# A change to a kernel

A Trainium2 kernel in raw Bass. Each change is traced through the code before it is run; then its result is given, and at the end why.

## The inputs

From the reference program:

~~~python
D_MODEL = 1024
BATCH = 1
SEQ = 512
DEPTH = 1
ATT_GROUPS = ((128, 1), (512, 4), (2048, 16))
N_ATT_GROUPS = 3
ATT_HEADS_PER_GROUP = 4
ATT_HEAD_DIM = 128
N_ATT_HEADS = N_ATT_GROUPS * ATT_HEADS_PER_GROUP
ATT_GROUP_WIDTH = ATT_HEADS_PER_GROUP * ATT_HEAD_DIM
ATT_BLOCK = 128
ML_HEADS = 8
ML_QK_DIM = 64
ML_V_DIM = 128
ML_QK_WIDTH = ML_HEADS * ML_QK_DIM
ML_V_WIDTH = ML_HEADS * ML_V_DIM
ML_CHUNK = 64
CONV_WIDTH = 4
D_FF = 4 * D_MODEL
N_BUCKETS = 32
MAX_DISTANCE = 2048
N_BRANCHES = 2
EPS = 1e-6
IN_SPLITS = (
    N_ATT_GROUPS * ATT_GROUP_WIDTH,
    N_ATT_GROUPS * ATT_GROUP_WIDTH,
    N_ATT_GROUPS * ATT_GROUP_WIDTH,
    ML_QK_WIDTH,
    ML_QK_WIDTH,
    ML_V_WIDTH,
    ML_V_WIDTH,
    ML_HEADS,
    ML_HEADS,
    N_BRANCHES * D_MODEL,
)
D_IN = sum(IN_SPLITS)
kernel_name = 'hybrid_dilated_attn_mlstm_block'
_drawn_inputs = setup_inputs
def setup_inputs(seed: int = 0) -> dict:
    key = jax.random.key(seed)
    ks = jax.random.split(key, 20)
    f32 = jnp.float32
    def w(k, shape, fan_in, gain=1.0):
        return jax.random.normal(k, shape, f32) * (gain * fan_in ** -0.5)
    def gain_vec(k, shape):
        return 1.0 + 0.02 * jax.random.normal(k, shape, f32)
    gate_bias_offset = jnp.stack([jnp.zeros((ML_HEADS,), f32),
                                  jnp.linspace(3.0, 6.0, ML_HEADS, dtype=f32)])
    return {
        'x': jax.random.normal(ks[0], (BATCH, SEQ, D_MODEL), f32),
        'c': jax.random.normal(ks[1], (BATCH, D_MODEL), f32),
        'w_ada': w(ks[2], (DEPTH, D_MODEL, 6 * D_MODEL), D_MODEL, 0.5),
        'b_ada': 0.02 * jax.random.normal(ks[3], (DEPTH, 6 * D_MODEL), f32),
        'norm1_g': gain_vec(ks[4], (DEPTH, D_MODEL)),
        'norm2_g': gain_vec(ks[5], (DEPTH, D_MODEL)),
        'w_in': w(ks[6], (DEPTH, D_MODEL, D_IN), D_MODEL),
        'b_if': gate_bias_offset + 0.1 * jax.random.normal(ks[7], (DEPTH, 2, ML_HEADS), f32),
        'conv_w': w(ks[8], (DEPTH, CONV_WIDTH, 2 * ML_QK_WIDTH), CONV_WIDTH),
        'conv_b': 0.02 * jax.random.normal(ks[9], (DEPTH, 2 * ML_QK_WIDTH), f32),
        'q_norm_g': gain_vec(ks[10], (DEPTH, ATT_HEAD_DIM)),
        'k_norm_g': gain_vec(ks[11], (DEPTH, ATT_HEAD_DIM)),
        'rel_bias': 0.5 * jax.random.normal(ks[12], (N_BUCKETS, N_ATT_HEADS), f32),
        'mlstm_norm_g': gain_vec(ks[13], (DEPTH, ML_V_WIDTH)),
        'w_att_out': w(ks[14], (DEPTH, ATT_GROUP_WIDTH, D_MODEL), ATT_GROUP_WIDTH),
        'w_ml_out': w(ks[15], (DEPTH, ML_V_WIDTH, D_MODEL), ML_V_WIDTH),
        'w_out': w(ks[16], (DEPTH, D_MODEL, D_MODEL), D_MODEL),
        'w_ff1': w(ks[17], (DEPTH, D_MODEL, D_FF), D_MODEL),
        'w_ff2': w(ks[18], (DEPTH, D_FF, D_MODEL), D_FF),
    }
def setup_inputs(seed=0):
    import zlib
    import numpy as np
    out = dict(_drawn_inputs(seed))
    spreads = {}
    factors = {'norm1_g': 8.0,
     'norm2_g': 6.129,
     'conv_b': 64.0,
     'q_norm_g': 8.0,
     'k_norm_g': 8.0,
     'rel_bias': 4.803,
     'mlstm_norm_g': 38.786}
    for name, (base, spread) in spreads.items():
        noise = np.random.default_rng([zlib.crc32(name.encode()), seed]).standard_normal(out[name].shape)
        drawn = base * np.exp(spread * noise) if base else spread * noise
        out[name] = __import__('jax').numpy.asarray(drawn.astype(out[name].dtype))
    for name, factor in factors.items():
        out[name] = (out[name] * factor).astype(out[name].dtype)
    return out
~~~

## The kernel

This version passes the check below. Parts that the changes do not touch are left out, as marked.

~~~python
from contextlib import ExitStack
import math
import numpy as np
import concourse.bass as bass
from concourse import mybir
ALU = mybir.AluOpType
ACT = mybir.ActivationFunctionType
AX = mybir.AxisListType
F32 = mybir.dt.float32
F32R = mybir.dt.float32r
P = 128
KB = 1024
SEQ = 512
D = 1024
DC = D // P
TT = SEQ // P
D_FF = 4 * D
NBUCK = 32
MAXDIST = 2048
GROUPS = ((128, 1), (512, 4), (2048, 16))
NG = 3
AH = 4
DH = 128
MLH = 8
DK = 64
DV = 128
TAPS = 4
# ... lines 28 to 37 left out
TW = (3 * P - 1, 2 * P - 1, 2 * P - 1)
TO = (0, TW[0], TW[0] + TW[1])
TSUM = sum(TW)
U_CONV = 0
U_MO = 8
U_MV = 16
U_ATT = 24
U_YML = 60
U_YATT = 76
U_OUT = 92
# ... lines 48 to 53 stand in the diff
    large = exact + (np.log(d / np.float32(exact)) / np.float32(math.log(MAXDIST / exact))
                     * np.float32(NBUCK - exact)).astype(np.int32)
# ... lines 56 to 66 left out
def block_kernel(nc, x, c, w_ada, b_ada, norm1_g, norm2_g, w_in, b_if, conv_w, conv_b, q_norm_g, k_norm_g,
# ... lines 68 to 70 left out
    def at(name, kb, shape, dt=F32):
        off = base + int(kb * KB)
        assert off + 4 * int(np.prod(shape[1:])) <= limit, name
        return nc.alloc_sbuf_tensor_at(name, shape, dt, offset=off)
    xT = at("xT", 0, [P, DC, SEQ])
    wraw = at("wraw", 16, [P, RING, DC, P])
    whi = at("whi", 32, [P, RING, DC, P], F32R)
    wlo = at("wlo", 48, [P, RING, DC, P], F32R)
    uhi = at("uhi", 64, [P, DC, SEQ], F32R)
    ulo = at("ulo", 80, [P, DC, SEQ], F32R)
# ... lines 81 to 88 stand in the diff
    relb = at("relb", 127.75, [NBUCK + 1, NG * AH])
    xtok = at("xtok", 128, [P, TT, D])
# ... lines 91 to 94 left out
    stage = at("stage", 144, [P, AH, 4 * P])
    n1sq = at("n1sq", 184, [P, 2, SEQ])
# ... lines 97 to 102 stand in the diff
    cacc = at("cacc", 188.0625, [P, 2, SEQ])
    csig = at("csig", 192.0625, [P, SEQ])
    csum = at("csum", 184, [MLH, SEQ])
    frow = at("frow", 156, [NG * AH, TSUM])
    negM = at("negM", 194.125, [32 + MLH, SEQ], F32R)
    EW = (0, 512, 896, 1152, 1280)
    expd = at("expd", 160, [P, TT, SEQ])
    dcl = at("dcl", 168, [P, TT, P])
    wts = at("wts", 170, [P, 2, EW[4]])
    vext = at("vext", 180, [P, 2, TT, DV + 1])
# ... lines 113 to 118 stand in the diff
    sqlo = at("sqlo", 192.125, [P, SEQ], F32R)
    rsb = at("rsb", 136, [P, 2, SEQ])
# ... lines 121 to 133 left out
    mrow = at("mrow", 168, [AH, NG, SEQ])
    lrow = at("lrow", 174, [AH, NG, SEQ])
# ... lines 136 to 151 left out
    CO = 204.25
    ident = at("ident", CO, [P, P])
    ones = at("ones", CO + 0.5, [P, P])
    cols = at("cols", CO + 1, [P, P])
    adac = at("adac", CO + 1.5, [P, 48])
    small = at("small", CO + 1.75, [P, 112])
    eT = at("eT", CO + 2.25, [P, 2, TT, MLH])
    stats = at("stats", CO + 2.5, [P, 2, NG, TT, AH])
# ... lines 160 to 162 left out
    sc = small[:, 0:8]
    scE = small[:, 8:16]
    a1, sh1 = small[:, 16:24], small[:, 24:32]
    a2, sh2 = small[:, 32:40], small[:, 40:48]
    gate1, gate2 = small[:, 48:56], small[:, 56:64]
    qgs = small[:, 64:65]
    emT = small[:, 72:104].rearrange("p (t h) -> p t h", t=TT)
    bif = small[:, 104:105]
# ... lines 171 to 183 stand in the diff
        frow_out, stage_in = sem("frow_out"), sem("stage_in")
        out_done = [sem(f"out{i}_stored") for i in range(2)]
        consts, identity_ok, if_zero = sem("consts_set"), sem("identity_made"), sem("if_zeroed")
        w_hi, w_lo, unit_done = sem("w_hi_ready"), sem("w_lo_ready"), sem("unit_done")
        bank_read = [sem(f"bank{i}_read") for i in range(2)]
        vec_t, vec_c = sem("vec_transposed"), sem("vec_columns")
        silu_e, silu_c = sem("silu_exp"), sem("silu_ready")
        ada_acc, ada_t, ada_ok = sem("ada_accumulated"), sem("ada_transposed"), sem("ada_columns")
# ... lines 192 to 195 left out
                                            sem("e_columns"))
        em_ok = sem("exp_neg_m")
# ... lines 198 to 203 stand in the diff
        nq_ok, nsq, nrr, nrs, hn_ok = sem("nq_copied"), sem("num_squares"), sem("num_var"), sem("num_rstd"), sem("hn_ready")
# ... lines 205 to 208 left out
        pt_mm, pt_ok, pv_mm, o_ok = sem("probs_transposed"), sem("probsT_ready"), sem("pv"), sem("o_copied")
        st_mm, st_ok, md_ok, me_ok, mw_ok = (sem("stats_turned"), sem("stats_rows"), sem("merge_diff"),
# ... lines 211 to 221 left out
        def slab(u):
# ... lines 223 to 245 left out
            return cols_of(w_ff2[0], (j - 8) * P, DC, q * D)
        def kchunks(u):
            return AH if U_YATT <= u < U_OUT and (u - U_YATT) % 2 else DC
# ... lines 249 to 263 stand in the diff
                    sp.wait_ge(w_lo, u - RING + 1)
                src, kc = slab(u)
                sp.dma_start(wraw[:, u % RING, 0:kc, :], src).then_inc(w_in_sem[u % RING], 16)
            for i in range(8):
                ada(i)
                if i == 2:
                    sp.wait_ge(if_zero, 2)
                    sp.dma_start(ifraw[:, :, 0:MLH],
                                 w_in2[:, C_MI:C_MI + MLH].rearrange("(k p) n -> p k n", p=P)).then_inc(if_in, 16)
                    sp.dma_start(ifraw[:, :, 32:32 + MLH],
                                 w_in2[:, C_MF:C_MF + MLH].rearrange("(k p) n -> p k n", p=P)).then_inc(if_in, 16)
            for u in range(RING):
# ... lines 276 to 284 stand in the diff
                    sp.wait_ge(frow_out, 16)
                    sp.wait_ge(if_mm, 1)
                    for g, (w, c0) in enumerate(((2 * P, 0), (P, 2 * P), (P, 3 * P))):
                        src = bass.AP(tensor=f_dram.ap().tensor, offset=g * AH * TSUM + TO[g],
                                      ap=[[1, P], [TSUM, AH], [1, w]])
                        sp.dma_start(stage[:, :, c0:c0 + w], src).then_inc(stage_in, 16)
            out_tok = out[0].rearrange("(t p) d -> p t d", p=P)
            for n in range(DC):
                sp.wait_ge(xo_ok, n + 1)
                sp.dma_start(out_tok[:, :, n * P:(n + 1) * P], obuf[:, n % 2]).then_inc(out_done[n % 2], 16)
            for b in range(2):
                sp.wait_ge(out_done[b], 16 * DC // 2)
        @block.gpsimd
        def _(pool):
            nc.gpsimd.memset(ident[:], 0.0).then_inc(pool_step, 1)
# ... lines 300 to 302 left out
            pool.wait_ge(vec_t, 1)
# ... lines 304 to 316 left out
            for u in range(N_UNITS):
                pool.wait_ge(w_hi, u + 1)
                kc, s = kchunks(u), u % RING
                nc.gpsimd.tensor_tensor(wlo[:, s, 0:kc, :], wraw[:, s, 0:kc, :], whi[:, s, 0:kc, :].bitcast(F32),
                                        ALU.subtract).then_inc(w_lo, 1)
                if U_MV + 4 <= u < U_MV + 4 + MLH:
                    mask(u - U_MV - 4)
                if u == U_FF + RING - 1:
                    pool.wait_ge(r2_ok, 1)
                    for d in range(1, DC, 2):
                        pool.wait_ge(xa_ok, d + 1)
                        nc.gpsimd.tensor_tensor(xa[:, d, :], xa[:, d, :], rs2[:], ALU.mult).then_inc(v_g, 1)
        @block.scalar
        def _(act):
            count = [0]
            def link(ins):
                count[0] += 1
                ins.then_inc(act_step, 1)
                act.wait_ge(act_step, count[0])
            def high(u):
                act.wait_ge(w_in_sem[u % RING], 16 * (u // RING + 1))
                if u >= RING:
                    act.wait_ge(unit_done, u - RING + 1)
                kc, s = kchunks(u), u % RING
                nc.scalar.copy(whi[:, s, 0:kc, :], wraw[:, s, 0:kc, :]).then_inc(w_hi, 1)
# ... lines 342 to 348 stand in the diff
            rows_of(conv_w[0].rearrange("t (a p) -> (t a) p", p=P), K_CW, TAPS * DC)
            rows_of(conv_b.rearrange("b (a p) -> (b a) p", p=P), K_CB, DC)
            rows_of(q_norm_g, K_QG, 1)
            rows_of(k_norm_g, K_KG, 1)
            rows_of(mlstm_norm_g.rearrange("b (a p) -> (b a) p", p=P), K_MG, DC)
            act.dma_start(onehot[:], one_hot).then_inc(oh_in, 16)
            act.wait_ge(if_zero, 1)
            act.dma_start(relb[0:NBUCK, :], rel_bias).then_inc(oh_in, 16)
# ... lines 357 to 364 stand in the diff
                if d >= 2:
# ... lines 366 to 368 left out
            nc.scalar.copy(ifhi[:], ifraw[:]).then_inc(if_hi, 1)
# ... lines 370 to 372 left out
            nc.scalar.activation(n1rs[:], n1rs[:], ACT.Exp, scale=-0.5).then_inc(x_rs, 1)
# ... lines 374 to 383 left out
            def after(u):
                act.wait_ge(unit_done, u + 1)
                if u + RING < N_UNITS:
# ... lines 387 to 398 stand in the diff
            nc.scalar.preload_act_table_set("natural_log_exp_and_others")
            act.wait_ge(eT_ok, 1)
            nc.scalar.activation(emT, eT[:, 1], ACT.Exp).then_inc(em_ok, 1)
            def m_exp(h):
# ... lines 403 to 405 left out
                nc.scalar.activation(diagonal, dcl[:], ACT.Exp).then_inc(ex_dg, 1)
# ... lines 407 to 410 left out
            def m_high(h):
                act.wait_ge(hg_ok, h + 1)
                nc.scalar.copy(hhi[:, h, :], hg[:]).then_inc(h_hi, 1)
            def m_norm(h):
# ... lines 415 to 421 left out
                nc.scalar.activation(nv, nv, ACT.Exp, scale=-0.5).then_inc(nrs, 1)
            for h in range(MLH):
# ... lines 424 to 427 left out
                nc.scalar.copy(mvT[:], G(u)).then_inc(bank_read[u % 2], 1)
                m_exp(h)
                if h >= 2:
# ... lines 431 to 436 stand in the diff
                act.wait_ge(mx_ok, j + 1)
                for t in range(TT):
# ... lines 439 to 443 left out
            def o_copy(j):
# ... lines 445 to 447 left out
                nc.scalar.copy(outT[:, j, :].rearrange("p (s r) -> p s r", r=dil),
                               ps[:, 7, :].rearrange("p (r s) -> p s r", r=dil)).then_inc(o_ok, 1)
            def rstd(n):
# ... lines 451 to 454 left out
                nc.scalar.activation(rsb[:, n % 2, :], rsb[:, n % 2, :], ACT.Exp, scale=-0.5).then_inc(qk_rs, 1)
# ... lines 456 to 511 left out
            for n in range(DC):
# ... lines 513 to 516 left out
                dst = sq2[:, n % 2, :] if n else sqacc[:]
# ... lines 518 to 524 left out
            for q in range(4):
# ... lines 526 to 534 left out
                for j in range(8):
                    after(U_FF + 16 * q + 8 + j)
                    if q == 3 and j >= 1:
# ... lines 538 to 541 left out
                        nc.scalar.copy(obuf[:, n % 2], ps[:, 4 + n % 2, :].rearrange("p (t d) -> p t d", t=TT)).then_inc(
# ... lines 543 to 545 left out
            nc.scalar.copy(obuf[:, 1], ps[:, 5, :].rearrange("p (t d) -> p t d", t=TT)).then_inc(xo_ok, 1)
        @block.vector
        def _(dve):
            count = [0]
            V = nc.vector
            def link(ins):
                count[0] += 1
                ins.then_inc(dve_step, 1)
                dve.wait_ge(dve_step, count[0])
            G = lambda u: ps[:, u % 2, :]
            V.memset(relb[32:33, :], 1.0).then_inc(if_zero, 1)
            V.memset(ifraw[:], 0.0).then_inc(if_zero, 1)
            V.memset(ones[:], 1.0).then_inc(consts, 1)
            V.memset(selr[:].bitcast(F32), 0.0)
            dve.wait_ge(consts, 1)
            link(V.tensor_copy(onesr[:], ones[:]))
            dve.wait_ge(identity_ok, 1)
            V.tensor_copy(selr[0:MLH, :], ident[0:MLH, 0:MLH])
# ... lines 564 to 594 stand in the diff
            V.scalar_tensor_tensor(out=a1, in0=adac[:, 8:16], scalar=1.0, in1=cols[:, K_N1:K_N1 + DC],
                                   op0=ALU.add, op1=ALU.mult).then_inc(ada_ok, 1)
            dve.wait_ge(ada_ok, 1)
            for d in range(DC):
# ... lines 599 to 604 left out
                V.tensor_tensor(ulo[:, d, :], n1t[:, d % 2, :], uhi[:, d, :].bitcast(F32), ALU.subtract).then_inc(
# ... lines 606 to 610 left out
            V.scalar_tensor_tensor(out=az, in0=z, scalar=-1.0, in1=z, op0=ALU.mult, op1=ALU.max).then_inc(lf_a, 1)
# ... lines 612 to 618 left out
            link(V.tensor_tensor_scan(rows[0:8, 1, :], rows[0:8, 2, :], rows[0:8, 0, :], 0.0, ALU.mult, ALU.max))
            link(V.scalar_tensor_tensor(out=rows[0:8, 2, :], in0=csum[:], scalar=-1.0, in1=rows[0:8, 1, :],
                                        op0=ALU.mult, op1=ALU.subtract))
            link(V.memset(negM[:].bitcast(F32), 0.0))
# ... lines 623 to 636 stand in the diff
                                     cols[:, K_CB + u:K_CB + u + 1], ALU.mult, ALU.add))
                for t in range(TAPS - 1):
                    ins = V.scalar_tensor_tensor(out=cacc[:, u % 2, :], in0=cpad[:, u % 2, t:t + SEQ], scalar=cw(t),
                                                 in1=cacc[:, u % 2, :], op0=ALU.mult, op1=ALU.add)
                    if t < TAPS - 2:
                        link(ins)
                ins.then_inc(cv_acc, 1)
                if u >= 1:
                    silu_mul(u - 1)
                if u == 1:
                    dve.wait_ge(eT_t, 1)
                    V.tensor_copy(eT[:], ps[:, 3, 0:64].rearrange("p (a t h) -> p a t h", a=2, t=TT)).then_inc(eT_ok, 1)
            silu_mul(7)
            for u in range(U_MO, U_MV):
                if u == U_MO:
# ... lines 652 to 655 left out
                    for b in range(4):
# ... lines 657 to 671 stand in the diff
                if h >= 1:
                    dve.wait_ge(h_hi, h)
                    dve.wait_ge(h_lo, h)
                V.scalar_tensor_tensor(out=hg[:], in0=ps[:, 4, :], scalar=cols[:, K_MG + h:K_MG + h + 1],
                                       in1=mo[:, h, :], op0=ALU.mult, op1=ALU.mult).then_inc(hg_ok, 1)
            def m_low(h):
# ... lines 678 to 683 stand in the diff
                    dve.wait_ge(ex_dg, h)
                for j in range(TT):
# ... lines 686 to 688 left out
            def m_weights(h, j):
                bank, c0 = ((2, 0), (3, 0), (2, 0), (3, 384))[j]
                w = SEQ - j * P
                dve.wait_ge(ms_mm, 4 * h + (1, 3, 4, 3)[j])
# ... lines 693 to 696 left out
                V.tensor_tensor(wts[:, h % 2, EW[j]:EW[j + 1]], ps[:, bank, c0:c0 + w],
                                expd[:, j, j * P:], ALU.mult).then_inc(wt_ok, 1)
            def m_vext(h):
# ... lines 700 to 702 left out
                V.tensor_copy(vext[:, h % 2, :, 0:DV], ps[:, 4, :].rearrange("p (t d) -> p t d", t=TT)).then_inc(vx_ok, 1)
            num = ps[:, 6:8, :].rearrange("p b (i w) -> p (b i) w", w=256)
            def m_norm(h):
# ... lines 706 to 714 left out
                V.tensor_tensor(nv, ss, nd, ALU.mult).then_inc(nrr, 1)
                dve.wait_ge(nrs, h + 1)
# ... lines 717 to 722 stand in the diff
                m_clamp(h)
# ... lines 724 to 728 left out
                if h >= 2:
# ... lines 730 to 735 stand in the diff
                if j >= 1:
# ... lines 737 to 749 left out
                V.tensor_scalar(stats[:, 0, g, :, h], mx, -1.0, None, ALU.mult).then_inc(mx_ok, 1)
            def normed(n):
# ... lines 752 to 756 left out
                dst, gain = ((qn, qgs), (kn, cols[:, K_KG:K_KG + 1]))[part]
# ... lines 758 to 810 left out
                        p_copy(j - 1)
# ... lines 812 to 818 stand in the diff
            def weigh():
                dve.wait_ge(st_ok, NG)
                link(V.tensor_tensor(mtop[:], mrow[:, 0], mrow[:, 1], ALU.min))
                link(V.tensor_tensor(mtop[:], mtop[:], mrow[:, 2], ALU.min))
                V.tensor_tensor(mrow[:], mtop[:].unsqueeze(1).to_broadcast([AH, NG, SEQ]), mrow[:], ALU.subtract).then_inc(
# ... lines 824 to 832 left out
                V.tensor_tensor(mrr[32:32 + AH], mrow[:], mrr[0:AH].bitcast(F32), ALU.subtract).then_inc(mw_ok, 1)
            def merge(h):
# ... lines 835 to 839 left out
                else:
                    dve.wait_ge(o_ok, NG * AH)
# ... lines 842 to 846 left out
                V.tensor_tensor(mtmp[:, 0, :], mtmp[:, 0, :], mtmp[:, 2, :], ALU.add).then_inc(att_f, 1)
            for t in range(16):
                u = U_YML + t
                n, part = divmod(t, 2)
                if part == 1:
                    dve.wait_ge(unit_done, u + 1)
                    taken(dve, u - 1)
                    V.tensor_tensor(yml[:, n, :], G(u), gsig[:], ALU.mult).then_inc(bank_read[u % 2], 1)
                if t == 0:
                    v_tok(11)
# ... lines 857 to 865 stand in the diff
                if t >= 9 and t % 2 == 1:
                    h = (t - 9) // 2
                    dve.wait_ge(a_hi, h + 1)
                    V.tensor_tensor(alo[:, h, :], mtmp[:, 0, :], ahi[:, h, :].bitcast(F32), ALU.subtract).then_inc(a_lo, 1)
            for n in range(DC):
                u = U_YATT + 2 * n + 1
                dve.wait_ge(unit_done, u + 1)
# ... lines 873 to 877 left out
                V.tensor_tensor(yb, G(u), gsig[:], ALU.mult).then_inc(bank_read[u % 2], 1)
                taken(dve, u)
                V.tensor_tensor(yb, yb, yml[:, n, :], ALU.add).then_inc(y_ok, 1)
# ... lines 881 to 886 stand in the diff
                V.scalar_tensor_tensor(out=xT[:, n, :], in0=G(u), scalar=gate1[:, n:n + 1], in1=xT[:, n, :],
                                       op0=ALU.mult, op1=ALU.add).then_inc(bank_read[u % 2], 1)
                taken(dve, u)
                V.tensor_scalar(xa[:, n, :], xT[:, n, :], a2[:, n:n + 1], None, ALU.mult).then_inc(xa_ok, 1)
                if 1 <= n < DC - 1:
                    dve.wait_ge(s2_ok, n + 1)
                    V.tensor_tensor(sqacc[:], sqacc[:], sq2[:, n % 2, :], ALU.add).then_inc(s2_add, 1)
                    dve.wait_ge(s2_add, n)
            dve.wait_ge(r2_ok, 1)
            for d in range(DC + 2):
                if d < DC and d % 2 == 0:
                    V.tensor_tensor(xa[:, d, :], xa[:, d, :], rs2[:], ALU.mult).then_inc(v_f, 1)
                if d >= 2:
                    k = d - 2
                    dve.wait_ge(v_hi, k + 1)
                    V.scalar_tensor_tensor(out=ulo[:, k, :], in0=xa[:, k, :], scalar=sh2[:, k:k + 1],
                                           in1=uhi[:, k, :].bitcast(F32), op0=ALU.add, op1=ALU.subtract).then_inc(
                        v_lo, 1)
            for q in range(4):
                for j in range(8):
# ... lines 907 to 910 left out
                    V.tensor_tensor(hlo[:, j, :], r2buf[:], hhi[:, j, :].bitcast(F32), ALU.subtract).then_inc(f_lo, 1)
                    dve.wait_ge(f_lo, n + 1)
                for j in range(8):
                    n = 8 * q + j
                    u = U_FF + 16 * q + 8 + j
                    dve.wait_ge(unit_done, u + 1)
                    if q:
                        taken(dve, u - 16)
                    V.scalar_tensor_tensor(out=xT[:, j, :], in0=G(u), scalar=gate2[:, j:j + 1], in1=xT[:, j, :],
                                           op0=ALU.mult, op1=ALU.add).then_inc(bank_read[u % 2], 1)
# ... lines 921 to 935 stand in the diff
                for t in range(TT):
                    last = T.transpose(ps[:, d % 4, t * P:(t + 1) * P], xtok[:, t, d * P:(d + 1) * P], ident[:])
                last.then_inc(x_t, 1)
                if d >= 1:
                    pe.wait_ge(x_sq, d)
# ... lines 941 to 950 stand in the diff
            for k in range(DC):
                pe.wait_ge(u_lo, k + 1)
                T.matmul(ps[:, 2, :], ifhi[:, k, :], uhi[:, k, :], start=k == 0, stop=False)
# ... lines 954 to 956 left out
            def unit(u, mhi, mlo, ready=None):
# ... lines 958 to 967 left out
                last.then_inc(unit_done, 1)
            for u in range(U_CONV, U_MV):
# ... lines 970 to 977 left out
                if u == 7:
# ... lines 979 to 984 left out
                    for h in range(AH):
                        T.matmul(ps[:, 5, P * h:P * h + P], flip[:], stage[:, h, 2 * P:3 * P], start=True, stop=True)
                    for h in range(AH):
# ... lines 988 to 1000 stand in the diff
                    last = T.transpose(ps[:, 4, t * P:(t + 1) * P], hn[:, t, :], ident[:])
                last.then_inc(ht_mm, 1)
            def m_num(h):
# ... lines 1004 to 1007 left out
                for i in range(TT):
                    for j in range(i + 1):
                        c0 = EW[j] + (i - j) * P
                        last = T.matmul(ps[:, 6 + i // 2, (i % 2) * 256:(i % 2) * 256 + DV + 1], wts[:, h % 2, c0:c0 + P],
                                        vext[:, h % 2, j, :], start=j == 0, stop=j == i)
                last.then_inc(num_mm, 1)
# ... lines 1014 to 1025 stand in the diff
                    pe.wait_ge(wt_ok, 4 * h)
                    pe.wait_ge(ex_ok, h)
                if h >= 2:
# ... lines 1029 to 1034 stand in the diff
                if h >= 2:
                    pe.wait_ge(hg_ok, h - 1)
# ... lines 1037 to 1065 left out
            def p_turn(j):
# ... lines 1067 to 1069 left out
                for t in range(TT):
                    for half in ((0, 1) if j % NG == 0 and t else (1,)):
                        c0 = half * P if j % NG == 0 else 0
# ... lines 1073 to 1119 left out
            for t in range(16):
# ... lines 1121 to 1128 left out
                    p_v(10)
                if t == 2:
# ... lines 1131 to 1145 stand in the diff
                    if h:
                        pe.wait_ge(mb_rd, h)
                    for g in range(NG):
# ... lines 1149 to 1151 left out
            for t in range(16):
                if t % 2 == 0:
                    unit(U_YATT + t, uhi, ulo)
                else:
# ... lines 1156 to 1161 stand in the diff
            T.matmul(ps[:, 6, :], ones[:], sq2[:, (DC - 1) % 2, :], start=False, stop=True).then_inc(s2_mm, 1)
            def x_turn(n):
# ... lines 1164 to 1198 left out
~~~

## The check

Each version is built for the chip and then run in the instruction-level simulator with its race detector on. The run must end, and the outputs must be finite and agree with the reference within bounds. A version can fail by a data race, a semaphore race, a deadlock, NaN or inf, wrong values, a read of memory that it has not written, or a refusal by the build. The simulator fills memory that was never written with NaN and refuses most reads of bytes that still belong to an earlier tile.

## Change 1, to the kernel above

~~~diff
--- before.py
+++ after.py
@@ -48,6 +48,7 @@
 U_FF = 100
 N_UNITS = 164
 RING = 4
+WARM = 6
 def bucket_of(dist):
     exact = NBUCK // 2
     d = np.maximum(dist, exact).astype(np.float32)
@@ -81,8 +82,9 @@
     hhi = at("hhi", 96, [P, DC, SEQ], F32R)
     hlo = at("hlo", 112, [P, DC, SEQ], F32R)
     ada1 = at("ada1", 96, [P, 2 * D])
-    ada2 = at("ada2", 104, [P, 4 * D])
+    ada2 = at("ada2", 96, [P, 2 * D])
     vrows = at("vrows", 120, [P, P])
+    crow = at("crow", 194.25, [DC, P])
     flip = at("flip", 120, [P, P])
     rows = at("rows", 120.5, [P, 3, SEQ])
     onehot = at("onehot", 124, [NBUCK + 1, TSUM])
@@ -97,6 +99,8 @@
     n1t = at("n1t", 188, [P, 2, SEQ])
     n1rs = at("n1rs", 192, [P, SEQ])
     adabuf = at("adabuf", 160, [P, 3, 2 * D])
+    adabuf3 = at("adabuf3", 104, [P, 3, 2 * D])
+    ada3 = at("ada3", 96, [P, 2 * D])
     mqk = at("mqk", 128, [P, DC, SEQ])
     mo = at("mo", 144, [P, DC, SEQ])
     cpad = at("cpad", 184, [P, 2, SEQ + TAPS - 1])
@@ -113,6 +117,9 @@
     mvT = at("mvT", 184.125, [P, SEQ])
     hn = at("hn", 186.125, [P, TT, DV])
     hg = at("hg", 188.125, [P, SEQ])
+    kst = [at(f"kst{i}", o, [P, SEQ], F32R) for i, o in enumerate((108, 124))]
+    qst = [at(f"qst{i}", o, [P, SEQ], F32R) for i, o in enumerate((110, 126))]
+    qsw = [at(f"qsw{i}", o, [P, SEQ], F32R) for i, o in enumerate((190.125, 192.125))]
     qf = at("qf", 128, [P, 2, SEQ])
     sqhi = at("sqhi", 132, [P, 2, SEQ], F32R)
     sqf = at("sqf", 190.125, [P, SEQ])
@@ -171,13 +178,14 @@
     mx = small[:, 105:109]
     nq, nd, nr, ss, nv = (colb[:, 4 * i:4 * i + 4] for i in range(5))
     nf = colb[:, 20:24]
-    K_C, K_BADA, K_N1, K_N2, K_CW, K_CB, K_QG, K_KG, K_MG = 0, 8, 56, 64, 72, 104, 112, 113, 114
-    N_VEC = 122
+    K_BADA, K_N1, K_N2, K_CW, K_CB, K_QG, K_KG, K_MG = 0, 48, 56, 64, 96, 104, 105, 106
+    N_VEC = 114
     ps = nc.alloc_psum_tensor("ps", [P, 8, 512], F32)
     f_dram = nc.dram_tensor("toeplitz_rows", (NG * AH, TSUM), F32)
     with ExitStack() as ctx:
         def sem(name):
             return ctx.enter_context(nc.semaphore(name))
+        c_in, c_t = sem("c_in"), sem("c_transposed")
         vec_in, x_in, oh_in, if_in, bif_in = sem("vec_in"), sem("x_in"), sem("oh_in"), sem("if_in"), sem("bif_in")
         ada_in = [sem(f"ada_in{i}") for i in range(3)]
         w_in_sem = [sem(f"w_landed{i}") for i in range(RING)]
@@ -198,6 +206,7 @@
         fr_mm, fr_sb, flip_mm, bias_ok = sem("frow_product"), sem("frow_sbuf"), sem("bias_flipped"), sem("bias_ready")
         cv_acc, cv_sig, mqk_ok, mo_ok = sem("conv_sum"), sem("conv_sigmoid"), sem("mqk_ready"), sem("mo_ready")
         mv_t, vx_ok = sem("mv_transposed"), sem("v_ready")
+        st_hi, st_lo, pad_ok = sem("stack_hi"), sem("stack_lo"), sem("pad_zeroed")
         bc_mm, dc_ok, ex_dg, ex_ok, ex_msk = (sem("negM_broadcast"), sem("decay_clamped"), sem("decay_diagonal"),
                                                sem("decay_exp"), sem("decay_masked"))
         ms_mm, wt_ok, num_mm = sem("mscores"), sem("mweights"), sem("mnumerator")
@@ -249,15 +258,21 @@
         def taken(eng, u):
             eng.wait_ge(bank_read[u % 2], u // 2 + 1)
         diagonal = bass.AP(tensor=expd[:].tensor, offset=expd[:].offset, ap=[expd[:].ap[0], [SEQ + P, TT], [1, P]])
+        def ada_sums(i):
+            return i + 1 if i < 7 else i
         block = ctx.enter_context(nc.Block())
         @block.sync
         def _(sp):
+            sp.dma_start(crow[0:DC, :], c.rearrange("b (a p) -> (b a) p", p=P)).then_inc(c_in, 16)
             sp.dma_start(xtok[:], x[0].rearrange("(t p) d -> p t d", p=P)).then_inc(x_in, 16)
             def ada(i):
-                if i >= 3:
-                    sp.wait_ge(ada_acc, i - 2)
-                k, c0 = (i, 0) if i < 8 else ((i - 8) // 2, 2 * D * (1 + (i - 8) % 2))
-                sp.dma_start(adabuf[:, i % 3, :], w_ada[0, k * P:(k + 1) * P, c0:c0 + 2 * D]).then_inc(
+                if i == 10:
+                    sp.wait_ge(ada_t, 1)
+                elif i >= 3:
+                    sp.wait_ge(ada_acc, ada_sums(i - 3))
+                g, k = divmod(i, 8)
+                dst = adabuf if i < 16 else adabuf3
+                sp.dma_start(dst[:, i % 3, :], w_ada[0, k * P:(k + 1) * P, 2 * D * g:2 * D * (g + 1)]).then_inc(
                     ada_in[i % 3], 16)
             def weights(u):
                 if u >= RING:
@@ -276,9 +291,10 @@
                 weights(u)
             for u in range(RING, N_UNITS):
                 weights(u)
-                if RING + 7 <= u < RING + 15:
-                    ada(8 + 2 * (u - RING - 7))
-                    ada(9 + 2 * (u - RING - 7))
+                if RING + 6 <= u < RING + 14:
+                    ada(8 + u - RING - 6)
+                if u >= U_YATT + 2 and (u - U_YATT) % 2 == 0 and u < U_OUT + 2:
+                    ada(16 + (u - U_YATT - 2) // 2)
                 if u == RING + 4:
                     sp.wait_ge(fr_sb, 1)
                     sp.dma_start(f_dram.ap(), frow[:]).then_inc(frow_out, 16)
@@ -342,7 +358,6 @@
             G = lambda u: ps[:, u % 2, :]
             def rows_of(a, r0, n):
                 act.dma_start(vrows[r0:r0 + n, :], a).then_inc(vec_in, 16)
-            rows_of(c.rearrange("b (a p) -> (b a) p", p=P), K_C, DC)
             rows_of(b_ada.rearrange("b (a p) -> (b a) p", p=P), K_BADA, 48)
             rows_of(norm1_g.rearrange("b (a p) -> (b a) p", p=P), K_N1, DC)
             rows_of(norm2_g.rearrange("b (a p) -> (b a) p", p=P), K_N2, DC)
@@ -357,8 +372,8 @@
             act.dma_start(bif[0:MLH, :], b_if[0, 0:1, :].rearrange("a h -> h a")).then_inc(bif_in, 16)
             act.dma_start(bif[32:32 + MLH, :], b_if[0, 1:2, :].rearrange("a h -> h a")).then_inc(bif_in, 16)
             nc.scalar.preload_act_table_set("natural_log_exp_and_others")
-            act.wait_ge(vec_c, 1)
-            nc.scalar.activation(scE, cols[:, K_C:K_C + DC], ACT.Exp, scale=-1.0).then_inc(silu_e, 1)
+            act.wait_ge(c_t, 1)
+            nc.scalar.activation(scE, ps[:, 7, 0:DC], ACT.Exp, scale=-1.0).then_inc(silu_e, 1)
             for d in range(DC):
                 act.wait_ge(x_t, d + 1)
                 nc.scalar.copy(xT[:, d, :], ps[:, d % 4, :])
@@ -387,12 +402,27 @@
                     high(u + RING)
             for u in range(U_CONV, U_MO):
                 after(u)
+                if u >= 2:
+                    act.wait_ge(cv_acc, u - 1)
+                else:
+                    act.wait_ge(pad_ok, 1)
+                nc.scalar.copy(cpad[:, u % 2, TAPS - 1:], G(u)).then_inc(bank_read[u % 2], 1)
                 act.wait_ge(cv_acc, u + 1)
                 if u >= 1:
                     act.wait_ge(mqk_ok, u)
                 nc.scalar.activation(csig[:], cacc[:, u % 2, :], ACT.Sigmoid).then_inc(cv_sig, 1)
+            def m_stack(h):
+                own, other = (slice(DK * b, DK * b + DK) for b in (h % 2, 1 - h % 2))
+                act.wait_ge(mqk_ok, 5 + h // 2)
+                if h >= 2:
+                    act.wait_ge(ms_mm, 4 * (h - 1))
+                nc.scalar.copy(kst[h % 2][own, :], mqk[own, 4 + h // 2, :])
+                nc.scalar.copy(qst[h % 2][own, :], mqk[own, h // 2, :])
+                nc.scalar.copy(qsw[h % 2][other, :], mqk[own, h // 2, :]).then_inc(st_hi, 1)
             for u in range(U_MO, U_MV):
                 after(u)
+                if u == U_MV - 1:
+                    m_stack(0)
                 if u == U_MO:
                     act.wait_ge(bias_ok, 1)
                 nc.scalar.activation(mo[:, u - U_MO, :], G(u), ACT.Sigmoid).then_inc(bank_read[u % 2], 1)
@@ -431,6 +461,8 @@
                     m_high(h - 2)
                 if h >= 1:
                     m_norm(h - 1)
+                if h < MLH - 1:
+                    m_stack(h + 1)
             def exps(j):
                 g = j % NG
                 h = j // NG
@@ -564,31 +596,33 @@
             link(V.tensor_copy(selr[32:32 + MLH, :], ident[32:32 + MLH, 32:32 + MLH]))
             V.memset(small[:, 109:110], EPS).then_inc(consts, 1)
             V.memset(bias2[:], NEG).then_inc(consts, 1)
-            dve.wait_ge(vec_t, 1)
-            V.tensor_copy(cols[:, 0:N_VEC], ps[:, 4, 0:N_VEC]).then_inc(vec_c, 1)
-            dve.wait_ge(vec_c, 1)
-            V.tensor_scalar(qgs, cols[:, K_QG:K_QG + 1], DH ** -0.5, None, ALU.mult)
             dve.wait_ge(silu_e, 1)
             link(V.tensor_scalar(scE, scE, 1.0, None, ALU.add))
             link(V.reciprocal(scE, scE))
-            V.tensor_tensor(sc, cols[:, K_C:K_C + DC], scE, ALU.mult).then_inc(silu_c, 1)
-            dve.wait_ge(fr_mm, 1)
-            V.tensor_copy(frow[:, 0:512], ps[0:NG * AH, 5, :])
-            V.tensor_copy(frow[:, 512:TSUM], ps[0:NG * AH, 7, 0:TSUM - 512]).then_inc(fr_sb, 1)
+            V.tensor_tensor(sc, ps[:, 7, 0:DC], scE, ALU.mult).then_inc(silu_c, 1)
             dve.wait_ge(silu_c, 1)
             def ada(i):
                 dve.wait_ge(ada_in[i % 3], 16 * (i // 3 + 1))
                 if i >= 1:
-                    dve.wait_ge(ada_acc, i)
-                k = i if i < 8 else (i - 8) // 2
-                dst = ada1[:] if i < 8 else ada2[:, 2 * D * ((i - 8) % 2):2 * D * ((i - 8) % 2 + 1)]
+                    dve.wait_ge(ada_acc, ada_sums(i) - 1)
+                g, k = divmod(i, 8)
+                dst = (ada1, ada2, ada3)[g][:]
+                src = (adabuf, adabuf, adabuf3)[g][:, i % 3, :]
                 if k == 0:
-                    V.tensor_scalar(dst, adabuf[:, i % 3, :], sc[:, k:k + 1], None, ALU.mult).then_inc(ada_acc, 1)
+                    V.tensor_scalar(dst, src, sc[:, k:k + 1], None, ALU.mult).then_inc(ada_acc, 1)
                 else:
-                    V.scalar_tensor_tensor(out=dst, in0=adabuf[:, i % 3, :], scalar=sc[:, k:k + 1], in1=dst,
+                    V.scalar_tensor_tensor(out=dst, in0=src, scalar=sc[:, k:k + 1], in1=dst,
                                            op0=ALU.mult, op1=ALU.add).then_inc(ada_acc, 1)
-            for i in range(8):
+            for i in range(7):
                 ada(i)
+                if i == 5:
+                    dve.wait_ge(vec_t, 1)
+                    V.tensor_copy(cols[:, 0:N_VEC], ps[:, 4, 0:N_VEC]).then_inc(vec_c, 1)
+                    dve.wait_ge(vec_c, 1)
+                    V.tensor_scalar(qgs, cols[:, K_QG:K_QG + 1], DH ** -0.5, None, ALU.mult)
+                    dve.wait_ge(fr_mm, 1)
+                    V.tensor_copy(frow[:, 0:512], ps[0:NG * AH, 5, :])
+                    V.tensor_copy(frow[:, 512:TSUM], ps[0:NG * AH, 4, 0:TSUM - 512]).then_inc(fr_sb, 1)
             dve.wait_ge(ada_t, 1)
             link(V.tensor_tensor(adac[:, 0:16], ps[:, 7, 0:16], cols[:, K_BADA:K_BADA + 16], ALU.add))
             V.tensor_copy(sh1, adac[:, 0:8])
@@ -623,14 +657,13 @@
             link(V.tensor_scalar(negM[0:MLH, :], rows[0:8, 1, :], -1.0, None, ALU.mult))
             V.scalar_tensor_tensor(out=negM[32:32 + MLH, :], in0=rows[0:8, 1, :], scalar=-1.0,
                                    in1=negM[0:MLH, :].bitcast(F32), op0=ALU.mult, op1=ALU.subtract).then_inc(rows_ok, 1)
-            link(V.memset(cpad[:, :, 0:TAPS - 1], 0.0))
+            V.memset(cpad[:, :, 0:TAPS - 1], 0.0).then_inc(pad_ok, 1)
+            dve.wait_ge(pad_ok, 1)
             def silu_mul(u):
                 dve.wait_ge(cv_sig, u + 1)
                 V.scalar_tensor_tensor(out=mqk[:, u, :], in0=cacc[:, u % 2, :], scalar=1.0 if u < 4 else DK ** -0.5,
                                        in1=csig[:], op0=ALU.mult, op1=ALU.mult).then_inc(mqk_ok, 1)
             for u in range(U_CONV, U_MO):
-                dve.wait_ge(unit_done, u + 1)
-                V.tensor_copy(cpad[:, u % 2, TAPS - 1:], G(u)).then_inc(bank_read[u % 2], 1)
                 taken(dve, u)
                 cw = lambda t: cols[:, K_CW + DC * t + u:K_CW + DC * t + u + 1]
                 link(V.tensor_scalar(cacc[:, u % 2, :], cpad[:, u % 2, TAPS - 1:], cw(TAPS - 1),
@@ -657,15 +690,11 @@
                         r = slice(32 * b, 32 * b + 32)
                         last = V.tensor_copy(bias2[r, :, r], ps[r, 6, :].rearrange("p (h w) -> p h w", h=AH)[:, :, r])
                     last.then_inc(bias_ok, 1)
-                ada(8 + 2 * (u - U_MO))
-                ada(9 + 2 * (u - U_MO))
+                ada(8 + u - U_MO)
             dve.wait_ge(ada_t, 2)
-            link(V.tensor_tensor(adac[:, 16:48], ps[:, 7, 16:48], cols[:, K_BADA + 16:K_BADA + 48], ALU.add))
+            link(V.tensor_tensor(adac[:, 16:32], ps[:, 7, 16:32], cols[:, K_BADA + 16:K_BADA + 32], ALU.add))
             V.tensor_copy(gate1, adac[:, 16:24])
             V.tensor_copy(sh2, adac[:, 24:32])
-            V.scalar_tensor_tensor(out=a2, in0=adac[:, 32:40], scalar=1.0, in1=cols[:, K_N2:K_N2 + DC],
-                                   op0=ALU.add, op1=ALU.mult)
-            V.tensor_copy(gate2, adac[:, 40:48])
             V.memset(vext[:, :, :, DV:DV + 1], 1.0).then_inc(ada_ok, 1)
             def m_gate(h):
                 dve.wait_ge(ht_mm, h + 1)
@@ -678,6 +707,13 @@
                 dve.wait_ge(hg_ok, h + 1)
                 dve.wait_ge(h_hi, h + 1)
                 V.tensor_tensor(hlo[:, h, :], hg[:], hhi[:, h, :].bitcast(F32), ALU.subtract).then_inc(h_lo, 1)
+            def m_stack(h):
+                own, other = (slice(DK * b, DK * b + DK) for b in (h % 2, 1 - h % 2))
+                dve.wait_ge(st_hi, h + 1)
+                k, q = mqk[own, 4 + h // 2, :], mqk[own, h // 2, :]
+                V.tensor_tensor(kst[h % 2][other, :], k, kst[h % 2][own, :].bitcast(F32), ALU.subtract)
+                V.tensor_tensor(qst[h % 2][other, :], q, qst[h % 2][own, :].bitcast(F32), ALU.subtract)
+                V.tensor_tensor(qsw[h % 2][own, :], q, qst[h % 2][own, :].bitcast(F32), ALU.subtract).then_inc(st_lo, 1)
             def m_clamp(h):
                 dve.wait_ge(bc_mm, h + 1)
                 if h >= 1:
@@ -717,6 +753,7 @@
                 link(V.tensor_tensor(nf, nr, nv, ALU.mult))
                 V.tensor_tensor(hn[:], num[:, :, 0:DV], nf.unsqueeze(2).to_broadcast([P, TT, DV]), ALU.mult).then_inc(
                     hn_ok, 1)
+            m_stack(0)
             for h in range(MLH):
                 if h >= 2:
                     m_gate(h - 2)
@@ -730,6 +767,8 @@
                     m_low(h - 2)
                 if h >= 1:
                     m_norm(h - 1)
+                if h < MLH - 1:
+                    m_stack(h + 1)
             def scores(j):
                 g, h = j % NG, j // NG
                 dve.wait_ge(sc_mm, j + 1)
@@ -812,7 +851,7 @@
             def turn(g):
                 dil = GROUPS[g][1]
                 dve.wait_ge(st_mm, g + 1)
-                for dst, b in ((mrow, 2), (lrow, 3)):
+                for dst, b in ((mrow, 2 + 2 * g), (lrow, 3 + 2 * g)):
                     last = V.tensor_copy(dst[:, g, :].rearrange("p (s r) -> p s r", r=dil),
                                          ps[0:AH, b, :].rearrange("p (r s) -> p s r", r=dil))
                 last.then_inc(st_ok, 1)
@@ -857,9 +896,9 @@
                     scores(11)
                 if t == 2:
                     p_copy(11)
-                if 4 <= t < 7:
-                    turn(t - 4)
-                if t == 6:
+                if t == 4:
+                    for g in range(NG):
+                        turn(g)
                     weigh()
                 if t >= 8 and t % 2 == 0:
                     merge((t - 8) // 2)
@@ -881,6 +920,12 @@
                 dve.wait_ge(y_ok, n + 1)
                 dve.wait_ge(y_hi, n + 1)
                 V.tensor_tensor(ylo[:, n, :], yb, yhi[:, n, :].bitcast(F32), ALU.subtract).then_inc(y_lo, 1)
+                ada(16 + n)
+            dve.wait_ge(ada_t, 3)
+            link(V.tensor_tensor(adac[:, 32:48], ps[:, 7, 32:48], cols[:, K_BADA + 32:K_BADA + 48], ALU.add))
+            link(V.scalar_tensor_tensor(out=a2, in0=adac[:, 32:40], scalar=1.0, in1=cols[:, K_N2:K_N2 + DC],
+                                        op0=ALU.add, op1=ALU.mult))
+            link(V.tensor_copy(gate2, adac[:, 40:48]))
             for n in range(DC):
                 u = U_OUT + n
                 dve.wait_ge(unit_done, u + 1)
@@ -921,15 +966,11 @@
         @block.tensor
         def _(pe):
             T = nc.tensor
-            pe.wait_ge(vec_in, 16 * 9)
+            pe.wait_ge(c_in, 16)
             pe.wait_ge(identity_ok, 1)
-            T.transpose(ps[:, 4, 0:N_VEC], vrows[0:N_VEC, :], ident[0:N_VEC, 0:N_VEC]).then_inc(vec_t, 1)
-            pe.wait_ge(oh_in, 32)
+            T.transpose(ps[:, 7, 0:DC], crow[:], ident[0:DC, 0:DC]).then_inc(c_t, 1)
+            pe.wait_ge(x_in, 16)
             pe.wait_ge(consts, 1)
-            T.matmul(ps[0:NG * AH, 5, :], relb[:], onehot[:, 0:512], start=True, stop=True)
-            T.matmul(ps[0:NG * AH, 7, 0:TSUM - 512], relb[:], onehot[:, 512:TSUM], start=True, stop=True).then_inc(
-                fr_mm, 1)
-            pe.wait_ge(x_in, 16)
             for d in range(DC):
                 if d >= 4:
                     pe.wait_ge(x_sq, d - 3)
@@ -941,10 +982,24 @@
                     T.matmul(ps[:, 6, :], ones[:], n1sq[:, (d - 1) % 2, :], start=d == 1, stop=False).then_inc(x_ss, 1)
             pe.wait_ge(x_sq, DC)
             T.matmul(ps[:, 6, :], ones[:], n1sq[:, (DC - 1) % 2, :], start=False, stop=True).then_inc(x_ss, 1)
-            pe.wait_ge(ada_acc, 8)
-            pe.wait_ge(fr_sb, 1)
+            pe.wait_ge(vec_in, 16 * 8)
+            T.transpose(ps[:, 4, 0:N_VEC], vrows[0:N_VEC, :], ident[0:N_VEC, 0:N_VEC]).then_inc(vec_t, 1)
+            pe.wait_ge(oh_in, 32)
+            pe.wait_ge(vec_c, 1)
+            T.matmul(ps[0:NG * AH, 5, :], relb[:], onehot[:, 0:512], start=True, stop=True)
+            T.matmul(ps[0:NG * AH, 4, 0:TSUM - 512], relb[:], onehot[:, 512:TSUM], start=True, stop=True).then_inc(
+                fr_mm, 1)
+            for i in range(WARM):
+                T.matmul(ps[:, 3, :], ones[:], xT[:, 0, :], start=True, stop=True)
+            pe.wait_ge(ada_acc, 7)
+            pe.wait_ge(silu_c, 1)
             for i in range(16):
-                last = T.matmul(ps[:, 7, i:i + 1], ada1[:, i * P:(i + 1) * P], ones[:, 0:1], start=True, stop=True)
+                T.matmul(ps[:, 7, i:i + 1], ada1[:, i * P:(i + 1) * P], ones[:, 0:1], start=i == 0, stop=False,
+                         skip_group_check=True)
+            pe.wait_ge(ada_in[7 % 3], 16 * 3)
+            for i in range(16):
+                last = T.matmul(ps[:, 7, i:i + 1], adabuf[:, 7 % 3, i * P:(i + 1) * P], sc[:, 7:8], start=False,
+                                stop=True, skip_group_check=True)
             last.then_inc(ada_t, 1)
             pe.wait_ge(if_lo, 1)
             pe.wait_ge(x_sq, DC)
@@ -988,13 +1043,13 @@
                         last = T.matmul(ps[:, 6, P * h:P * h + P], flip[:], stage[:, h, 3 * P:], start=True, stop=True)
                     last.then_inc(flip_mm, 1)
             def m_scores(h, j):
-                r = slice(DK * (h % 2), DK * (h % 2) + DK)
                 bank, c0 = ((2, 0), (3, 0), (2, 0), (3, 384))[j]
                 w = SEQ - j * P
                 if j == 2:
                     pe.wait_ge(wt_ok, 4 * h + 1)
-                T.matmul(ps[:, bank, c0:c0 + w], mqk[r, 4 + h // 2, j * P:(j + 1) * P], mqk[r, h // 2, j * P:],
-                         start=True, stop=True).then_inc(ms_mm, 1)
+                k = kst[h % 2][:, j * P:(j + 1) * P]
+                T.matmul(ps[:, bank, c0:c0 + w], k, qst[h % 2][:, j * P:], start=True, stop=False)
+                T.matmul(ps[:, bank, c0:c0 + w], k, qsw[h % 2][:, j * P:], start=False, stop=True).then_inc(ms_mm, 1)
             def m_turn(h):
                 pe.wait_ge(hn_ok, h + 1)
                 for t in range(TT):
@@ -1014,12 +1069,11 @@
             for h in range(MLH):
                 unit(U_MV + h, uhi, ulo)
                 if h == 0:
-                    pe.wait_ge(ada_acc, 24)
-                    for i in range(32):
+                    pe.wait_ge(ada_acc, ada_sums(15))
+                    for i in range(16):
                         last = T.matmul(ps[:, 7, 16 + i:17 + i], ada2[:, i * P:(i + 1) * P], ones[:, 0:1], start=True,
                                         stop=True)
                     last.then_inc(ada_t, 1)
-                    pe.wait_ge(mqk_ok, DC)
                     pe.wait_ge(bias_ok, 1)
                     pe.wait_ge(ada_ok, 2)
                 else:
@@ -1029,6 +1083,7 @@
                     m_turn(h - 2)
                 T.matmul(ps[:, 5, :], selr[:, h:h + 1].to_broadcast([32 + MLH, P]), negM[:], start=True,
                          stop=True).then_inc(bc_mm, 1)
+                pe.wait_ge(st_lo, h + 1)
                 m_scores(h, 0)
                 m_scores(h, 1)
                 m_scores(h, 3)
@@ -1131,15 +1186,14 @@
                     p_turn(11)
                 if t == 3:
                     p_v(11)
-                if 4 <= t < 7:
-                    g = t - 4
-                    if g:
-                        pe.wait_ge(st_ok, g)
-                    for a in range(2):
-                        for i in range(TT):
-                            last = T.matmul(ps[0:AH, 2 + a, i * P:(i + 1) * P], stats[:, a, g, i, :], ident[:],
-                                            start=True, stop=True)
-                    last.then_inc(st_mm, 1)
+                if t == 4:
+                    pe.wait_ge(o_ok, NG * AH)
+                    for g in range(NG):
+                        for a in range(2):
+                            for i in range(TT):
+                                last = T.matmul(ps[0:AH, 2 + 2 * g + a, i * P:(i + 1) * P], stats[:, a, g, i, :],
+                                                ident[:], start=True, stop=True)
+                        last.then_inc(st_mm, 1)
                 if t >= 8 and t % 2 == 0:
                     h = (t - 8) // 2
                     pe.wait_ge(mw_ok, 1)
@@ -1156,6 +1210,12 @@
                     unit(U_YATT + t, ahi, alo, (a_lo, 0) if t == 1 else None)
             for n in range(DC):
                 unit(U_OUT + n, yhi, ylo, (y_lo, 0) if n == 0 else None)
+                if n == 0:
+                    pe.wait_ge(ada_acc, ada_sums(23))
+                    for i in range(16):
+                        last = T.matmul(ps[:, 7, 32 + i:33 + i], ada3[:, i * P:(i + 1) * P], ones[:, 0:1], start=True,
+                                        stop=True)
+                    last.then_inc(ada_t, 1)
             pe.wait_ge(s2_add, DC - 2)
             T.matmul(ps[:, 6, :], ones[:], sqacc[:], start=True, stop=False)
             pe.wait_ge(s2_ok, DC)
~~~

### Trace

1. The diff, hunk by hunk.
   - `WARM = 6` is new.
   - `ada2` moves to 96 KiB at half size. `crow` goes to 194.25. `adabuf3` takes 104..128 and `ada3` 96..104. `kst`/`qst` sit at 108, 124 / 110, 126, and `qsw` at 190.125 and 192.125.
   - The `K_*` indices lose the eight `c` columns, so `N_VEC` is 114. New semaphores are `c_in`, `c_t`, `st_hi`, `st_lo`, `pad_ok`.
   - `ada_sums` is new. Sync's `ada` is re-indexed, with group 2 issued at u = 78, 80, ..., 92.
   - ACT takes the silu input from bank 7, takes over the `cpad` copy and gains `m_stack`.
   - DVE sums seven of the first eight `ada` chunks, reads `frow` from banks 5 and 4, gains `m_stack`, does `turn` in one go, and does `ada(16 + n)` in the y loop.
   - PE transposes `crow`, reorders the vector work, adds warm-up matmuls, does chunk 7 itself, uses stacked scores, spreads the stats turn over banks 2..7, and adds a third `ada` turn in bank 7.

2. Start-up. `crow[0:DC, :]` lands under `c_in`, and PE waits `c_in` 16 and then transposes into `ps[:, 7, 0:DC]`. ACT waits `c_t`; DVE reads the same columns after `silu_e`. Does PE overwrite bank 7 too soon? The `ada` turn waits `silu_c` 1, which DVE posts on the instruction that reads those columns. Closed. `negM` shares bytes with `crow`, but its memset is on DVE after `silu_e`, which follows the transpose.

3. Vector rows. There are eight `rows_of` calls, matching 16 * 8. `vrows` gives 114 columns: 48 + 8 + 8 + 32 + 8 + 1 + 1 + 8 = 114. Bank 4 is reused by the one-hot product only after `vec_c`, and `frow` reads it after `fr_mm`. DVE's i == 5 block needs PE past the x loop, which needs nothing from that block in the printed lines.

4. Warm-up. Six matmuls write bank 3 after `x_sq` 8. The transposes themselves reuse banks on `x_sq`, so that count covers ACT's reading of the bank. The result is never read, and each has `start=True`.

5. Chunk 7. The first matmul with `start=i == 0` clears the bits of bank 7; the others find clear bits and overwrite, and the second sixteen accumulate. The Trainium skill's page on PSUM states this zero-region behaviour. `ada_in[1]` 48 covers chunks 1, 4, 7. Chunk 10 reuses slot 1 and waits `ada_t` 1. Chunk 11 waits `ada_sums(8)` = 8, and DVE reaches 8 after `ada(8)`. The counts agree. `ada(8)` overwrites `ada1` bytes after DVE's own wait on `ada_t` 1.

6. Conv. ACT at u = 0 and 1 waits `pad_ok`; at u = 2 it waits `cv_acc` 1, the release of slot 0; at u = 7 it waits 6, the release by u = 5. DVE waits through `taken(dve, u)`, which ACT's copy feeds. `silu_mul(u - 1)` needs `cv_sig` u, posted in ACT's turn u - 1. No cycle.

7. Stacked scores. `kst` holds k_hi in `own` and k_lo in `other`; `qst` holds q_hi and q_lo likewise, and `qsw` is swapped. The two matmuls sum hi·hi + lo·lo and hi·lo + lo·hi, which is the full product over 128 rows. Both DVE inputs of each subtract start at `own`. Slot reuse at h = 2 waits `ms_mm` 4, meaning scores 0 are finished; at h = 7 it waits 24, meaning scores 5 are finished. The removed `mqk_ok` 8 wait on PE is covered by `st_lo`.

8. Overlaps of the stacks. Is `cacc` still in use when `qsw[0]` is written? ACT has passed `bias_ok`, which DVE posts after `silu_mul(7)`. Is `hlo[6]` (124, `kst1`) written before scores 7 end? `m_low(6)` follows `ht_mm` 7; the printed loop turns only h - 2, so that turn stands after scores 7, and matmuls complete in order. Both close.

9. Stats turn. PE waits `o_ok` 12 at t == 4, and each group has its own bank pair 2 + 2g, 3 + 2g, so `turn` reads no bank that PE rewrites within that step. The merge's bank lines are left out.

10. Group 2 of `ada`. Sync's condition is `u >= U_YATT + 2`, first u = 78, calling `ada(16)`. There i >= 3, so it waits `ada_acc` >= `ada_sums(13)` = 13, reached during the `U_MO` loop. The DMA writes `adabuf3[:, 1, :]`, bytes 112..120 KiB: `hlo[0..3]`. Then i = 17 fills 120..128, and i = 18 fills 104..112, part of `hhi`.

11. Until when are `hhi` and `hlo` read? The `U_YML` units run 60..75. DVE's part 1 multiplies `G(u)` by `gsig` into `yml`, so odd units are the mLSTM output projections of `hhi`/`hlo`, the last being unit 75. PE's call lines are left out, but the `m_high`/`m_low` results have no other printed consumer and `w_ml_out` has eight chunks.

12. What orders `ada(16)` after unit 75? Just before it, `weights(78)` waits `w_lo` >= 75, i.e. Pool has finished `wlo` of unit 74. That follows `w_hi` 75, and `high(74)` waits `unit_done` >= 71, so only unit 70 is known finished. Could the wait imply more? Unit 74 itself needs `wlo` of 74, so `w_lo` 75 cannot imply unit 74 or 75 done. `wraw` is a separate ring from `whi`/`wlo`, so sync runs about eight units ahead.

13. Any other wait on sync between? The loop body has only `weights(u)`, the two `ada` conditions, the u == RING + 4 store and the earlier stage loads. None waits on `unit_done`. So the DMA into 112..120 KiB is unordered against the matmuls of units 71, 73 and 75 reading `hlo[0..3]`.

14. The DVE side of group 2. `ada3` (96..104) is written by `ada(16)` after `unit_done` 78, which is safe, and DVE reads `adabuf3` after `ada_in`. The third turn into bank 7 waits `ada_sums(23)` = 23, the right count. Only the DMA side lacks an ordering.

15. Weighing: start-up, conv, stacking and counts close. The first fault met is the early prefetch of `adabuf3` over `hlo`, unordered on every schedule, and with weights streaming ahead it probably lands during live reads. The race detector should report it before any value comparison. The residual doubt is the unseen PE operand lines for units 61..75.

Verdict before the run: it fails with a data race (chance of passing: 7 in 100).

### Result

The version failed with a data race.

~~~text
RaceCondition: Single-core race (core 0)
WRITE(adabuf3_75) without proper synchronization with prior op READ(hlo_56) which is PE instruction #2358, but this WRITE is only synchronized with PE instructions through #2353. The current op is SDMA packets on HWDGE queue of SP (qSPDynamicHW) engines 0,1,2,3,4,5,6,7,8,9,10,11,12,13,14,15 (#103 on engine 0).
Prior Instruction I-6905 :  PE Matmult out=[dt.float32@ps_set+512:[[4096, 128], [1, 512]]] in=[dt.float32r@hlo_56_set:[[4096, 128], [1, 512]], dt.float32r@whi_51_set+3072:[[4096, 128], [1, 128]]] start_tensor_calc=False stop_tensor_calc=False tile_size=(128, 128) tile_position=(0, 0) 
Current Instruction I-343 :  SP DMACopy wait:S[ada_accumulated]>=13 out=[dt.float32@adabuf3_75_set+2048:[[6144, 128], [1, 2048]]] in=[dt.float32@in_w_ada_dram_set+4096:[[6144, 128], [1, 2048]]] queue=qSPDynamicHW mode=Copy oob_is_err=True cce_op=AluOpType.bypass single_packet=False ant_dge_precooked=True  update:S[ada_in1]+=16
~~~

## Trying a fix

Steps 10 to 13 found it: I-343 is `ada(16)`, writing `adabuf3` slot 1 (+2048), and I-6905 reads `hlo[0]` with `whi` slot 3 (+3072), which fits unit 71. `ada_accumulated`>=13 orders neither. Sync needs `unit_done` 76 before its first group 2 chunk.

~~~diff
--- before.py
+++ after.py
@@ -295,4 +295,6 @@
                     ada(8 + u - RING - 6)
                 if u >= U_YATT + 2 and (u - U_YATT) % 2 == 0 and u < U_OUT + 2:
+                    if u == U_YATT + 2:
+                        sp.wait_ge(unit_done, U_YATT)
                     ada(16 + (u - U_YATT - 2) // 2)
                 if u == RING + 4:
~~~

Count 76 means unit 75 is finished, so every `hhi` and `hlo` read precedes all three `adabuf3` slots. Deadlock is the new risk: `weights(78)` is issued before the wait, and ACT needs only unit 78 in `after(74)`, so unit 75 can finish. `ada(16)` is consumed only after unit 77. The doubt left is a left-out buffer on 96 to 128 KiB or a later use of bank 7. Chance of passing: 85 in 100.

The patched version passed the check.

The run confirms that nothing reported remains after the added wait; the patched version was not run on a chip. The wait cures the fault and keeps group 2. Sync's later weight loads, from `weights(79)`, now also wait for unit 75, which gives up some run-ahead. "every `hhi` and `hlo` read precedes" is too wide: `hhi[:, j, :].bitcast(F32)` is read again in the later q loop. That unit 75 is the last reader before the prefetch rests on left-out operand lines. The same wait could stand in `ada(i)` at i == 16.

## Why change 1 failed

The rule comes from the code and the message: a DMA that overwrites an operand must be ordered after that operand's last reader, here by a semaphore chain, and a chain from an earlier unit does not serve. Before the change every `ada` chunk was loaded into `adabuf`, at 160 to 184 KiB, so no `ada` load wrote over `hhi` or `hlo`.

A chip could be harmed: the Trainium skill's overview calls unsynchronised access to the same memory a real hazard, and live `hlo` could be overwritten. Not run.

The trace in hindsight. The forecast was right, by the true cause. Steps 10 and 12 decided it: slot 1 over `hlo[0..3]`, and `w_lo` 75 reaching back only to `unit_done` 71.

Step 11 rested on left-out operand lines; the message settles that `hlo` is the matmul's operand in an odd-bank unit. Step 4's reading of `x_sq` and step 9's merge banks also rest on left-out lines. The patched version keeps those changes, so under this check they raise no complaint.

To carry over. When a prefetch is given a new buffer over an operand that is still in use, follow the issuing queue's waits back to the last unit known finished. A ring with separate raw and converted stages lets the loader run two ring depths ahead, here eight units.
